# A change to a kernel

A Trainium2 kernel in raw Bass. Each change is traced through the code before it is run; then its result is given, and at the end why.

## The inputs

From the reference program:

~~~python
D_MODEL = 2048
BATCH = 1
SEQ = 256
DEPTH = 2
N_META = 16
HEAD_DIM = 64
SSM_WIDTH = D_MODEL // 2
SSM_GROUP = 16
SSM_GROUPS = SSM_WIDTH // SSM_GROUP
SSM_STATE = 64
FOX_WIDTH = D_MODEL // 4
FOX_HEADS = FOX_WIDTH // HEAD_DIM
DSA_WIDTH = D_MODEL - SSM_WIDTH - FOX_WIDTH
DSA_HEADS = DSA_WIDTH // HEAD_DIM
KV_RANK = D_MODEL // 16
IDX_HEADS = 16
IDX_DIM = 64
TOPK_MAX = 256
ROPE_THETA = 500000.0
ROT_DIM = HEAD_DIM // 4
D_FF = 11 * D_MODEL // 4
CONV_WIDTH = 3
Q_BLOCK = 128
LN_EPS = 1e-5
RMS_EPS = 1e-6
NEG_INF = -1e30
DT_MIN = 0.001
DT_MAX = 0.1
ALPHA = (2.0 * DEPTH) ** 0.25
BETA = (8.0 * DEPTH) ** -0.25
IN_SPLITS = (SSM_WIDTH, FOX_WIDTH, FOX_WIDTH, FOX_WIDTH, FOX_HEADS, DSA_WIDTH, KV_RANK,
             IDX_HEADS * IDX_DIM, IDX_DIM, IDX_HEADS)
IN_WIDTH = sum(IN_SPLITS)
SPLIT_POINTS = tuple(int(s) for s in np.cumsum(IN_SPLITS)[:-1])
GROUP_SPLIT_POINTS = (SSM_WIDTH, SSM_WIDTH + FOX_WIDTH)
kernel_name = 'hybrid_s5_fox_dsa_trunk'
~~~

The reference program's inputs, by name, type and shape:

~~~text
x: float32 [1, 256, 2048]
meta_tokens: float32 [16, 2048]
ln_in_g: float32 [2048]
ln_in_b: float32 [2048]
w_in: float32 [2, 2048, 4312]
ssm_lam_re: float32 [2, 64, 64]
ssm_lam_im: float32 [2, 64, 64]
ssm_log_dt: float32 [2, 64]
ssm_b_re: float32 [2, 64, 64, 16]
ssm_b_im: float32 [2, 64, 64, 16]
ssm_c_re: float32 [2, 64, 16, 64]
ssm_c_im: float32 [2, 64, 16, 64]
ssm_d: float32 [2, 1024]
ssm_glu_w: float32 [2, 1024, 1024]
ssm_glu_b: float32 [2, 1024]
fox_f_bias: float32 [2, 8]
kv_norm_g: float32 [2, 128]
w_kv_up: float32 [2, 128, 1024]
mix_norm_g: float32 [2, 2048]
w_out: float32 [2, 2048, 2048]
ln1_g: float32 [2, 2048]
ln1_b: float32 [2, 2048]
w_up: float32 [2, 2048, 11264]
conv_w: float32 [2, 3, 11264]
conv_b: float32 [2, 11264]
w_down: float32 [2, 5632, 2048]
ln2_g: float32 [2, 2048]
ln2_b: float32 [2, 2048]
~~~

## The kernel

This version passes the check below. Parts that the changes do not touch are left out, as marked.

~~~python
from contextlib import ExitStack
import concourse.bass as bass
import numpy as np
from concourse import mybir
F32 = mybir.dt.float32
F32R = mybir.dt.float32r
ALU = mybir.AluOpType
ACT = mybir.ActivationFunctionType
AX_X = mybir.AxisListType.X
P = 128
D_MODEL, SEQ, N_META, DEPTH = 2048, 256, 16, 2
NT = SEQ + N_META
HEAD = 64
SSM_W, GROUP, STATE = D_MODEL // 2, 16, 64
HEADS = 8
KV_RANK = 128
IDX_HEADS = 16
TOPK = min(256, SEQ // 4)
D_FF = 11 * D_MODEL // 4
ALPHA = (2.0 * DEPTH) ** 0.25
# ... lines 21 to 25 left out
TWO_PI_LOW = 6.283185
ROUND = 12582912.0
DT = D_MODEL // P
FT = D_FF // P
UT = SSM_W // P
ST = SSM_W // GROUP * STATE // P
MASK_T = 96
QT = [(s, min(MASK_T, NT - s)) for s in range(0, NT, MASK_T)]
NQ = len(QT)
KB = 4
SLOTS = 4
PHASES = {"in": (15, DT // KB, 1), "glu": (4, UT // KB, 4), "late": (2, DT // KB, 2), "gated": (8, UT // KB, 4),
          "fox": (8, 1, 1), "out": (8, 1, 8), "up": (FT, DT // KB, 2), "down": (8, FT // KB, 8)}
SPLIT = ("in", "late", "gated", "fox", "out", "up", "down")
RAMP = (8, 5)
BLOCKS_PER_LAYER = sum(g * b for g, b, _ in PHASES.values())
GROUPS_PER_LAYER = sum(g for p, (g, _, _) in PHASES.items() if p != "in")
SPLIT_PER_LAYER = sum(PHASES[p][0] * PHASES[p][1] for p in SPLIT)
def first_block(layer, phase):
    names = list(PHASES)
    return layer * BLOCKS_PER_LAYER + sum(PHASES[n][0] * PHASES[n][1] for n in names[:names.index(phase)])
def first_group(layer, phase):
    names = list(PHASES)[1:]
    return layer * GROUPS_PER_LAYER + sum(PHASES[n][0] for n in names[:names.index(phase)])
def first_split(layer, phase):
    return layer * SPLIT_PER_LAYER + sum(PHASES[n][0] * PHASES[n][1] for n in SPLIT[:SPLIT.index(phase)])
def first_low(layer, phase):
    mine = ("in",) if phase == "in" else ("late", "gated", "fox", "out", "up", "down")
# ... lines 54 to 60 stand in the diff
BLOCKS_IN = 2 * TILES_IN
WIDE = 4
WOVEN = 2 * WIDE
FIRST_BLOCKS = [0, 4, 1, 5, 2, 3, 6, 7]
AHEAD = 5
IN_ORDER = [(t, b) for b in range(2) for t in range(WIDE)] + [(t, b) for t in range(WIDE, TILES_IN) for b in range(2)]
STEPS = 2 * UT + 1
def blocks_at(step, pos):
    n = AHEAD + 7 * (step // 2) + 4 * (step % 2) + pos
    return [n] if n < BLOCKS_IN and not (step % 2 and pos == 3) else []
def tiles_before(step):
    n = AHEAD + 7 * (step // 2) + 4 * (step % 2)
    return sum(b for _, b in IN_ORDER[0:max(n, 0)])
ROPE_STEPS = {6: (0,), 7: (1, 2), 8: (3, 4), 9: (5, 6), 10: (7, 8), 13: (9,), 14: (10,), 15: (11, 12)}
ROPES = 17
LATE_ROPES = {9: 13, 10: 14, 17: 15, 18: 16}
MS_STEP = 6
KV_STEPS = {11: (0, 1), 12: (2, 3), 13: (4, 5), 14: (6, 7)}
GATE_STEP, FORMS_STEP, CUM_STEP = 8, 11, 12
SIDE = ([("rope", 0), ("ms", 0)] + [("rope", r) for r in range(1, 9)] + [("kv", t) for t in range(4)] +
        [("rope", 9), ("kv", 4), ("kv", 5), ("rope", 10), ("kv", 6), ("kv", 7), ("rope", 11), ("rope", 12)])
GELU_PARTS = {STEPS - 2: (0, UT // 2), STEPS - 1: (UT // 2, UT - 1)}
def side_bank(kind, n):
    return 2 + SIDE.index((kind, n)) % 2
CHUNKS = DT // 2
PIVOT = 4
EARLY = 6
NORM_PARTS = 1 + (DT - EARLY) // 2
SQ_DOWN = 12
SQ_PLACE = {3: 6, 4: 8, 5: 10, 6: 2, 7: 6}
LAST_T0 = (N_META - 2, N_META)
UNITS = 2 * HEADS * NQ
def unit(n):
    kind, i = n // (HEADS * NQ), n % (HEADS * NQ)
    return kind, 2 * (i // (2 * NQ)) + i % 2, i % (2 * NQ) // 2
def index_unit(n):
    return 2 * (n // (2 * NQ)) + n % 2, n % (2 * NQ) // 2
S_BANKS = (4, 5, 3)
V_BANKS = (4, 5, 7, 0, 1, 3)
Y_BANKS = (2, 2, 2, 4, 5, 6)
GATE_NORM = 3
GATED_FROM = 16
FOX_NORM = UNITS // 2 + 3
DRAIN_PARTS = {UNITS: range(0, 2), UNITS + 1: range(2, 3), UNITS + 2: range(3, 4)}
def out_banks(phase, g):
    if phase == "fox" and g == 0:
        return slice(2, 5, 2)
    first = 2 * ((g + (phase in ("fox", "out"))) % 2)
    return slice(first, first + 2, 1)
# ... lines 110 to 116 stand in the diff
PARAM = {}
_at = 0
for _name, _cols in (("lam_re", DEPTH * ST), ("lam_im", DEPTH * ST), ("log_dt", DEPTH * ST), ("powers", PW), ("ln_in_g", DT), ("ln_in_b", DT), ("ln1_g", DEPTH * DT), ("ln1_b", DEPTH * DT),
                     ("ln2_g", DEPTH * DT), ("ln2_b", DEPTH * DT), ("mix_g", DEPTH * DT),
                     ("conv", DEPTH * FT * 8), ("glu_b", DEPTH * UT),
                     ("d_skip", DEPTH * UT), ("kv_g", DEPTH), ("f_bias", DEPTH)):
    PARAM[_name] = (_at, _cols)
    _at += _cols
PARAM_COLS = _at
DECAY_COLS = PARAM["ln_in_g"][0]
def hybrid_trunk(nc, x, stream, consts, params, ssm_b, ssm_c, w_kv, out):
    with ExitStack() as ctx:
        def sem(name):
            return ctx.enter_context(nc.semaphore(name))
        base = (nc.sbuf_base + 63) // 64 * 64
        cursor = {"at": base}
        def place(name, shape, dt=F32, at=None):
            size = 4 * int(np.prod(shape[1:]))
            where = cursor["at"] if at is None else at
            t = nc.alloc_sbuf_tensor_at(name, shape, dt, offset=where)
            if at is None:
                cursor["at"] += (size + 31) // 32 * 32
            return t, where + (size + 31) // 32 * 32
        h, _ = place("h", [P, DT, NT])
        x_lo, _ = place("x_lo", [P, DT, NT], F32R, at=base)
        raw, _ = place("raw", [P, SLOTS, KB, 2 * P])
        w_hi, _ = place("w_hi", [P, SLOTS, KB, 2 * P], F32R)
        par, _ = place("par", [P, PARAM_COLS])
        ones, _ = place("ones_p", [P, P])
        rstd, _ = place("rstd", [P, NT])
        low = cursor["at"]
        x_hi, e = place("x_hi", [P, DT, NT], F32R, at=low)
        high = e
        g_both, ffn_end = place("g_both", [P, 2, FT, NT], F32R, at=high)
# ... lines 151 to 158 left out
        pivot, _ = place("pivot", [P, NT], at=e2)
        assert e <= nc.sbuf_usable_end, (e, nc.sbuf_usable_end)
        end = nc.sbuf_usable_end
        sq_first, e = place("sq_first", [P, DT, NT], at=high)
        first_pivot, _ = place("first_pivot", [P, NT], at=e)
# ... lines 164 to 167 left out
        proj, e = place("proj", [P, 36, NT], at=high)
        kv, e = place("kv", [P, 8, NT], at=e)
        y_lo = [place("gated_lo", [P, UT, NT], F32R, at=e)[0], place("attended_lo", [P, UT, NT], F32R, at=high)[0]]
        in_lo = [place("in_lo_a", [P, SLOTS // 2, KB, 2 * P], F32R, at=e)[0]]
        yssm, e = place("yssm", [P, UT, NT], at=e)
        gated_w = [place(f"gated_w{b}", [P, KB, 2 * P], F32R, at=a)[0] for b, a in enumerate(
            (high + 4 * NT * IQ0, high + 4 * NT * IQ0 + 4 * KB * 2 * P, high + 4 * NT * FV0, e))]
        wkv, e = place("wkv", [P, 1024], at=e)
        cst, e = place("cst", [P, CONST_COLS], at=e)
        ident_r, e = place("ident_r", [P, MASK_T], F32R, at=e)
        causal_r, e = place("causal_r", [P, MASK_T], F32R, at=e)
        sel_r, e = place("sel_r", [P, 2 * HEADS], F32R, at=e)
        mixer_end = e
        sq_out, _ = place("sq_out", [P, DT, NT], at=mixer_end)
        v_tok, e = place("v_tok", [P, 2, NQ, 512], at=mixer_end)
        y_tok, e = place("y_tok", [P, 2, NQ, 512], at=e)
        gate_sq, _ = place("gate_sq", [P, UT, NT], at=e - UT * NT * 4)
        work, e2 = place("work", [P, 2, NQ, NT], at=e)
        probs, e2 = place("probs", [P, 3, NT], at=e2)
        pt, e2 = place("pt", [P, 2, NQ, MASK_T], at=e2)
        relu, e2 = place("relu", [P, 4, NT], at=e2)
        dsa_bias, e = place("dsa_bias", [P, NQ, NT], F32R, at=e2)
        top8, e = place("top8", [P, NQ, 8], at=e)
        iw_tok, e = place("iw_tok", [P, NQ, 32], at=e)
        stat, e = place("stat", [P, 5, 8], at=e)
        attention_end = e
        y_at = (end - DT * NT * 4) // 32 * 32
        assert e <= y_at and w_lo_end <= y_at
        y_hi, e = place("y_hi", [P, DT, NT], F32R, at=y_at)
        b_st, e = place("b_st", [P, UT, 2, 4, GROUP], at=mixer_end)
        c_st, e = place("c_st", [P, UT, 2, 4, GROUP], at=e)
        abp, e = place("abp", [P, CH, 2, 4, 2 * GROUP], at=e)
        cap, e = place("cap", [P, 2, 2, 4, PW, 2 * GROUP], at=e)
        kexp, e = place("kexp", [P, CH, 4, 2 * GROUP], at=e)
        more_lo, e = place("in_lo_b", [P, SLOTS // 2, KB, 2 * P], F32R, at=e)
        in_lo.append(more_lo)
        abt, e = place("abt", [P, CH, 2, P], at=e)
# ... lines 205 to 211 stand in the diff
        side, e = place("side", [P, 2, NT], at=max(e, y_at + UT * NT * 4))
        cum, e = place("cum", [P, NT], F32R, at=e)
        a_re, e = place("a_re", [P, UT, 2, 4, PW], at=max(e, sq_down_end))
        a_im, e = place("a_im", [P, UT, 2, 4, PW], at=e)
        angle, e = place("angle", [P, ST, PW], at=e)
        mag, e = place("mag", [P, ST, PW], at=e)
        z_re, e = place("z_re", [P, ST], at=e)
        z_im, e = place("z_im", [P, ST], at=e)
        assert e <= end, (e, end)
        ps = ctx.enter_context(nc.psum_tensor("ps", [P, 8, 512], F32))
        def const(name, rows=P, cols=None):
            at, n = CONST[name]
            return cst[0:rows, at:at + (cols or n)]
        def rope_tile(r):
            if r < 9:
                return proj[:, IQ0 + r - 1 if r else IK, :]
            return kv[:, r - 9, :] if r < 13 else proj[:, DQ0 + r - 13, :]
        def squares_of(n):
            return (sq_down if n % 2 == 0 else sq_out) if n else sq_first
        def square_at(n, g):
            return SQ_PLACE[g] if n % 2 == 0 else 2 * g
        def squared_by(n, part):
            return 4 + NORM_PARTS * (n - 1) + part + 1
        def group_done(n, g):
            return first_group((n - 1) // 2, "out" if n % 2 else "down") + g + 3
        def w_low(phase, slot):
            if phase == "in":
# ... lines 239 to 242 left out
        def param(name, at, n=1, rows=P):
            o = PARAM[name][0] + at
            return par[0:rows, o:o + n]
# ... lines 246 to 258 left out
        turns_made, table_made, abs_made, zeroed = (sem(n) for n in ("turns_made", "table_made", "abs_made", "zeroed"))
        abp_made, abt_mm, abt_made, cap_made, k_mm, kexp_made, skip_made = (sem(n) for n in (
            "abp_made", "abt_mm", "abt_made", "cap_made", "k_mm", "kexp_made", "skip_made"))
        p_made, p_read, s_made, y_mm, y_read = (sem(n) for n in ("p_made", "p_read", "s_made", "y_mm", "y_read"))
# ... lines 263 to 282 left out
        def _(sp):
# ... lines 284 to 290 left out
            for l in range(DEPTH):
                mixer, gates, ffn = (first_block(l, p) + SLOTS for p in ("in", "glu", "late"))
                end_at = min(first_block(l + 1, "in") + SLOTS, DEPTH * BLOCKS_PER_LAYER)
                for first, last, free, count in ((mixer, gates, in_lo_made, first_low(l, "in")),
                                                 (gates, ffn, block_used, gates - SLOTS),
                                                 (ffn, end_at, lo_made, first_low(l, "late"))):
                    with sp.Fori(0, (last - first) // SLOTS) as it:
                        for b in range(SLOTS):
                            src = stream[bass.ds(it * SLOTS + (first + b), 1), :, :].rearrange("a p (k m) -> p (a k) m", k=KB)
                            sp.wait_ge(free, it * SLOTS + (count + b + 1))
                            sp.dma_start(raw[:, b, :, :], src).then_inc(w_loaded[b], 16)
            for c in range(4):
                sp.wait_ge(h_made, CHUNKS * 2 * DEPTH + 2 * (c + 1))
                sp.dma_start(out[:, 4 * c:4 * c + 4, :], h[:, 4 * c:4 * c + 4, :]).then_inc(stored, 16)
            sp.wait_ge(stored, 64)
        @block.gpsimd
        def _(pool):
            nc.gpsimd.memset(ones[:, :], 1.0).then_inc(ones_made, 1)
            for l in range(DEPTH):
                if l:
                    pool.wait_ge(mean_made, 2 * l + 1)
                else:
                    pool.wait_ge(par_loaded, 16)
                pool.dma_start(cst[:, :], consts).then_inc(mix_loaded, 16)
                pool.dma_start(wkv[:, :], w_kv[l]).then_inc(mix_loaded, 16)
                pool.dma_start(b_st[:, :, :, :, :], ssm_b[l]).then_inc(mix_loaded, 16)
                pool.dma_start(c_st[:, :, :, :, :], ssm_c[l]).then_inc(mix_loaded, 16)
                nc.gpsimd.memset(abp[:, :, :, :, :], 0.0).then_inc(zeroed, 1)
                nc.gpsimd.memset(cap[:, :, :, :, :, :], 0.0).then_inc(zeroed, 1)
# ... lines 320 to 326 stand in the diff
                return LAST_T0[0] if l == DEPTH - 1 else 0
            def products(l, phase, rhs, ready, t0=0, wide=None):
                groups, blocks, body = PHASES[phase]
                b0, g0 = first_block(l, phase), first_group(l, phase)
                s0 = first_low(l, phase)
                with ExitStack() as loop:
                    it = loop.enter_context(pe.Fori(1, groups // body)) if groups > body else 0
                    for g in range(body):
                        pe.wait_ge(psum_free, it * body + g0 + g + 1)
                        for b in range(blocks):
                            n = g * blocks + b
                            slot = (b0 + n) % SLOTS
                            pe.wait_ge(lo_made, it * (body * blocks) + (s0 + n + 1))
                            banks = out_banks(phase, g)
                            if wide:
                                wide_block(phase, slot, b, banks.start, blocks * KB, wide, ready if g == 0 else None, t0)
                            else:
                                split_block(phase, slot, b, banks, blocks * KB, rhs, ready if ready and g == 0 else None, t0)
                        if phase != "up" and g == 2:
                            pe.wait_ge(h_summed, 2 * (2 * l + (phase == "down")) + 2)
                            for k in range(2):
                                mm = pe.matmul(ps[:, 4, 0:NT], ones[:, :], hsum[:, k, :], start=k == 0, stop=k == 1)
                            mm.then_inc(pivot_made, 1)
            def split_block(phase, slot, b, banks, tiles, rhs, ready=None, t0=0, part=range(KB)):
                lo_w = w_low(phase, slot)
                for kk in part:
                    k = b * KB + kk
                    if ready and k % 2 == 0:
# ... lines 355 to 415 left out
            def layer_norm_sums(n):
                last = [(h, DT - 2), (h, DT - 1)]
                folded = [(hsum, 0), (hsum, 1)]
                for i, (part, k) in enumerate(last + folded if n % 2 else folded + last):
                    if k == DT - 2:
                        pe.wait_ge(psum_free, group_done(n, 7))
                    elif k == 0:
                        pe.wait_ge(mean_summed, n)
                    mm = pe.matmul(ps[:, 5, 0:NT], ones[:, :], part[:, k, :], start=i == 0, stop=i == 3)
                mm.then_inc(mean_made, 1)
                last = square_at(n, 7)
                for i, k in enumerate((last, last + 1, 0, 1)):
                    if i == 0:
                        pe.wait_ge(squared, squared_by(n, NORM_PARTS - 1))
                    elif i == 2:
                        pe.wait_ge(sq_summed, n + 1)
                    mm = pe.matmul(ps[:, 6, 0:NT], ones[:, :], squares_of(n)[:, k, :], start=i == 0, stop=i == 3)
                mm.then_inc(var_made, 1)
            def decay_transposes(l, m):
                pe.wait_ge(abp_made, l * UT + m + 1)
                if l * UT + m:
                    pe.wait_ge(p_read, l * UT + m)
                for i in range(2 * CH):
                    mm = pe.transpose(ps[:, 4 + i // 4, i % 4 * P:i % 4 * P + P],
                                      abp[:, i // 2, i % 2, :, :].rearrange("p e q -> p (e q)"), const("ident"))
                mm.then_inc(abt_mm, 1)
            def chunk_kernel(l, m):
                pe.wait_ge(cap_made, l * UT + m + 1)
# ... lines 444 to 450 stand in the diff
                pe.wait_ge(abt_made, l * UT + m + 1)
                if m:
                    pe.wait_ge(y_read, l * UT + m)
                for c in range(2):
                    for s in range(CH):
                        for e in range(4):
                            rows = slice(32 * e, 32 * e + 32)
                            mm = pe.matmul(ps[:, 4 + e, c * NJ:c * NJ + NJ], abt[rows, s, c, :],
                                           proj[rows, U0 + m, s * NJ:s * NJ + NJ], start=s == 0, stop=s == CH - 1)
                mm.then_inc(p_made, 1)
            def chunk_outputs(l, m):
                pe.wait_ge(skip_made, l * UT + m + 1)
                pe.wait_ge(s_made, l * UT + m + 1)
                for k in range(CH):
                    pe.matmul(ps[:, 6, k * NJ:NT], kexp[:, k, :, :].rearrange("p e q -> p (e q)"),
                              proj[:, U0 + m, 0:(CH - k) * NJ], start=k == 0, stop=False)
                for r in range(CH):
                    for c in range(2):
                        for e in range(4):
                            mm = pe.matmul(ps[32 * e:32 * e + 32, 6, r * NJ + 1:r * NJ + NJ], cap[:, m % 2, c, e, r + 1, :],
                                           states[:, e, c, 0:NJ - 1], start=False, stop=r == CH - 1 and c == 1)
                mm.then_inc(y_mm, 1)
            def in_blocks(l, blocks):
                for n in blocks:
                    if n < WOVEN:
                        if n == 0:
                            pe.wait_ge(psum_free, first_group(l, "glu") + 2)
# ... lines 478 to 488 left out
                    t0 = query_t0(l) if IQ0 <= t < IQ0 + 8 or FQ0 <= t < FQ0 + 4 else 0
# ... lines 490 to 507 left out
            def side_products(l, step, half):
# ... lines 509 to 519 left out
                if half < len(kvs):
# ... lines 521 to 523 left out
                    pe.matmul(ps[:, side_bank("kv", t), 0:NT], wkv[:, t * P:(t + 1) * P], proj[:, PADT, :],
                              start=True, stop=True).then_inc(kv_mm, 1)
            def fox_block(l, n, part=range(KB)):
                if n:
                    pe.wait_ge(psum_free, first_group(l, "fox") + n + 1)
                else:
                    pe.wait_ge(prob_made, l * UNITS + UNITS - 2)
                    pe.wait_ge(yt_made, 6 * l + NQ)
                    pe.wait_ge(ylo_made, 4 * l + 3)
                pe.wait_ge(lo_made, first_low(l, "fox") + n + 1)
                split_block("fox", (first_block(l, "fox") + n) % SLOTS, 0, out_banks("fox", n), KB,
                            lambda k: (y_hi[:, UT + k, :], y_lo[1][:, k, :]), None, query_t0(l), part)
            def late_half(l, n):
                g, b = n // 8, n // 2 % 4
                if n % 8 == 0:
                    pe.wait_ge(psum_free, first_group(l, "late") + 2 * g + 1)
                pe.wait_ge(lo_made, first_low(l, "late") + n // 2 + 1)
                split_block("late", (first_block(l, "late") + n // 2) % SLOTS, b, out_banks("late", 0), DT, x_parts, None, query_t0(l),
                            range(2 * (n % 2), 2 * (n % 2) + 2))
            def gated_half(l, n):
                g, b = n // 4, n // 2 % 2
                if n % 4 == 0:
                    pe.wait_ge(psum_free, first_group(l, "gated") + g + 2)
                pe.wait_ge(lo_made, first_low(l, "gated") + n // 2 + 1)
                split_block("gated", (first_block(l, "gated") + n // 2) % SLOTS, b, out_banks("gated", 0), UT, lambda k: (y_hi[:, k, :], y_lo[0][:, k, :]),
                            (lambda k: (ylo_made, 4 * l + k // 4 + 1)) if n < 4 else None, query_t0(l),
                            range(2 * (n % 2), 2 * (n % 2) + 2))
            def late_rope(l, r):
                pe.wait_ge(roped, l * ROPES + r)
                if r == 13:
                    pe.wait_ge(glu_sd, l + 1)
                pe.wait_ge(psum_free, first_group(l, "late") + (r - 13) // 2 + 1 + 2)
                pe.matmul(ps[:, rope_bank(r), 0:NT], const("perm"), rope_tile(r), start=True, stop=True).then_inc(rot_made, 1)
            def score_pair(l, n):
                kind, hd, q = unit(n)
                qs, qn = QT[q]
                ke = qs + qn
                heads = [(hd, ps[0:qn, S_BANKS[n % 3], 0:ke]), (hd + 1, ps[0:qn, S_BANKS[(n + 1) % 3], 0:ke])]
                if n >= 2:
                    pe.wait_ge(prob_made, l * 48 + n - 1)
                if n == 2:
                    pe.wait_ge(psum_free, first_group(l, "late") + 2)
                query, key = (proj[:, FQ0 + hd // 2, qs:ke], proj[:, FK0 + hd // 2, 0:ke]) if kind == 0 else (
                    proj[:, DQ0 + hd // 2, qs:ke], kv[:, hd // 2, 0:ke])
                for d, s in heads:
                    rows = slice(HEAD * (d % 2), HEAD * (d % 2) + HEAD)
                    pe.matmul(s, query[rows, :], key[rows, :], start=True, stop=False)
                if kind == 0:
                    for d, s in heads:
                        rows = slice(HEAD * (d % 2), HEAD * (d % 2) + HEAD)
                        pe.matmul(s, sel_r[rows, HEADS + d:HEADS + d + 1].to_broadcast([HEAD, qn]), cum[rows, 0:ke],
                                  start=False, stop=False)
                for d, s in heads:
                    if kind == 0:
                        mm = pe.matmul(s[:, qs:ke], ident_r[0:qn, 0:qn], causal_r[0:qn, 0:qn], start=False, stop=True)
                    else:
                        mm = pe.matmul(s, ident_r[0:qn, 0:qn], dsa_bias[0:qn, q, 0:ke], start=False, stop=True)
                    mm.then_inc(score_made, 1)
            def prob_transposes(l, n):
                q = unit(n)[2]
                qs, qn = QT[q]
# ... lines 585 to 587 left out
                for c in range(q + 1):
                    ks, kn = QT[c]
                    at = (q - c) * MASK_T
# ... lines 591 to 603 left out
            def transpose_values(l, kind):
                for n in range(kind * NQ, (kind + 1) * NQ):
                    ks, kn = QT[n % NQ]
                    for t in range(4):
                        src = proj[:, FV0 + t, ks:ks + kn] if n < NQ else kv[:, 4 + t, ks:ks + kn]
                        mm = pe.transpose(ps[0:kn, V_BANKS[n], t * P:t * P + P], src, const("ident"))
                    mm.then_inc(vt_made, 1)
            def index_scores(l, n):
# ... lines 612 to 616 left out
                pe.matmul(ps[0:qn, 4 + n % 4, 0:qs + qn], proj[b, IQ0 + j // 2, qs:qs + qn],
                          proj[b, IK, 0:qs + qn], start=True, stop=True).then_inc(idx_mm, 1)
            def gate_half(l, i):
# ... lines 620 to 624 left out
                for kk in range(2 * part, 2 * part + 2):
                    for j in range(2):
                        k = n % 2 * KB + kk
                        mm = pe.matmul(ps[:, 2 * (g % 2) + j, 0:NT], raw[:, n % SLOTS, kk, j * P:j * P + P],
                                       proj[:, U0 + k, :], start=k == 0, stop=k == UT - 1)
                if part:
                    mm.then_inc(block_used, 1)
            def output_transposes(l, kind, q):
# ... lines 633 to 637 left out
                for t in range(4):
                    mm = pe.transpose(ps[:, Y_BANKS[n], t * MASK_T:t * MASK_T + qn],
# ... lines 640 to 643 left out
            for l in range(DEPTH):
# ... lines 645 to 647 left out
                pe.wait_ge(zeroed, 3 * (l + 1) + (2 if l == DEPTH - 1 else 0))
# ... lines 649 to 674 left out
                for q, (qs, qn) in enumerate(QT):
                    mm = pe.transpose(ps[0:qn, 2, 32 * q:32 * q + 24], proj[0:24, FFIW, qs:qs + qn], const("ident", 24, 24))
# ... lines 677 to 730 left out
                products(l, "down", lambda k: (g_hi[:, k, :], g_lo[:, k, :]), lambda k: (g_made, FT * l + k + 2),
                         LAST_T0[1] if l == DEPTH - 1 else 0, (lambda k: g_both[:, :, k, :]) if l == DEPTH - 1 else None)
                layer_norm_sums(ln + 1)
        @block.scalar
        def _(act):
            def cast(l, phase, n, loop=0):
# ... lines 737 to 741 left out
                act.activation(w_hi[:, slot, :, :], raw[:, slot, :, :], ACT.Copy).then_inc(hi_made, 1)
            def layer_norm(n, gain, shift, following=None):
# ... lines 744 to 755 left out
                for c in range(CHUNKS):
                    act.wait_ge(scaled, CHUNKS * n + c + 1)
                    for k in range(2 * c, 2 * c + 2):
                        last = act.activation(h[:, k, :], h[:, k, :], ACT.Identity, bias=param(shift[0], shift[1] + k),
                                              scale=param(gain[0], gain[1] + k))
                    last.then_inc(h_made, 1)
                    if n < 2 * DEPTH:
                        act.wait_ge(h_made, CHUNKS * n + c + 1)
                        act.activation(x_hi[:, 2 * c:2 * c + 2, :], h[:, 2 * c:2 * c + 2, :], ACT.Copy).then_inc(xhi_made, 1)
# ... lines 765 to 785 left out
            layer_norm(0, ("ln_in_g", 0), ("ln_in_b", 0), (0, "in"))
            for l in range(DEPTH):
                ln = 2 * l + 1
                def read_tile(n):
                    t = IN_ORDER[n][0]
                    bank = t if t < WIDE else t % 2
                    act.wait_ge(block_used, first_block(l, "in") + (n + 1 if n >= WOVEN else 6 if n < 6 else 8))
                    dst, src = proj[:, t, :], ps[:, bank, 0:NT]
                    if t < U0 + UT:
                        dst = dst.rearrange("p (r j) -> p r j", r=CH)
                        src = src.rearrange("p (j r) -> p r j", r=CH)
                    if t == FFIW:
                        for half in range(2):
                            act.activation(proj[64 * half:64 * half + 64, IK, :], ps[64:P, bank, 0:NT], ACT.Copy)
                    if l == DEPTH - 1 and (IQ0 <= t < IQ0 + 8 or FQ0 <= t < FQ0 + 4):
                        dst, src = dst[:, LAST_T0[0]:NT], src[:, LAST_T0[0]:NT]
                    act.activation(dst, src, ACT.Copy, scale=SCALE if FQ0 <= t < FQ0 + 4 else 1.0).then_inc(in_read, 1)
                def wave_table(m):
                    n = l * UT + m
                    act.wait_ge(turns_made, n + 1)
                    if n:
                        act.wait_ge(s_made, n)
                    tr = turns[:, 0, :, :]
                    act.activation(turns[:, 1, :, :], tr, ACT.Abs).then_inc(abs_made, 1)
                    act.activation(table[:, 1, :, :], tr, ACT.Sin, scale=TWO_PI_LOW)
                    act.activation(table[:, 2, :, :], tr, ACT.Sin, scale=-TWO_PI_LOW)
                    act.activation(table[:, 3, :, :], tr, ACT.Sin, scale=TWO_PI_LOW)
                    act.wait_ge(abs_made, n + 1)
# ... lines 814 to 826 stand in the diff
                    act.activation(proj[:, U0 + m, :].rearrange("p (j r) -> p r j", r=CH), ps[:, 6, 0:NT].rearrange("p (r j) -> p r j", r=CH),
                                   ACT.Copy).then_inc(y_read, 1)
                for n in range(2 * SLOTS, AHEAD + SLOTS):
                    cast(l, "in", n)
                def gelu(first, last):
                    act.wait_ge(y_read, UT * l + last)
                    u = proj[:, U0 + first:U0 + last, :]
                    act.activation(u, u, ACT.Gelu_apprx_tanh).then_inc(gelu_made, 1)
                def read_fox_values():
                    for n in range(NQ):
                        kn = QT[n][1]
                        act.wait_ge(vt_made, 6 * l + n + 1)
                        act.activation(v_tok[0:kn, 0, n, :], ps[0:kn, V_BANKS[n], :], ACT.Copy).then_inc(fox_v_made, 1)
                for step in range(STEPS):
                    m = step // 2
                    if step in GELU_PARTS:
                        gelu(*GELU_PARTS[step])
                    if step == STEPS - 1:
                        read_fox_values()
                    if step == MS_STEP + 1:
                        act.wait_ge(ckv_ms, l + 1)
                        act.activation(rstd[:, :], ps[:, side_bank("ms", 0), 0:NT], ACT.Sqrt, bias=RMS_EPS, scale=1.0 / KV_RANK).then_inc(ckv_sd, 1)
                    if step == GATE_STEP:
                        act.wait_ge(f_neg, l + 1)
                        act.activation(fgate[:, 1, :], fgate[:, 1, :], ACT.Exp).then_inc(f_exp, 1)
                        act.wait_ge(f_exp, l + 1)
                        act.activation(fgate[:, 1, :], fgate[:, 1, :], ACT.Ln, bias=1.0).then_inc(f_ln, 1)
                    kvs = KV_STEPS.get(step, ())
                    for i in range(4):
                        if i % 2 == 0 and kvs:
                            t = kvs[i // 2]
                            act.wait_ge(kv_mm, l * 8 + t + 1)
                            act.activation(kv[:, t, :], ps[:, side_bank("kv", t), 0:NT], ACT.Copy).then_inc(kv_made, 1)
# ... lines 860 to 925 left out
                def high_part(c):
# ... lines 927 to 930 left out
                    src = yssm[:, 4 * c:4 * c + 4, :] if c < 2 else proj[:, 4 * c - 8:4 * c - 4, :]
                    act.activation(y_hi[:, 4 * c:4 * c + 4, :], src, ACT.Copy).then_inc(yhi_made, 1)
                for n in range(UNITS + 3):
# ... lines 934 to 941 left out
                    if n in (7, 15):
                        g = n // 8
                        act.wait_ge(block_used, first_block(l, "late") + 4 * (g + 1))
                        t = slice(LAST_T0[0] if l == DEPTH - 1 else 0, NT)
                        act.activation(proj[:, DQ0 + 2 * g:DQ0 + 2 * g + 2, t], ps[:, 0:2, t], ACT.Copy, scale=SCALE).then_inc(psum_free, 1)
                    if 2 <= n < UNITS // 2 + 2:
# ... lines 948 to 953 left out
                        act.activation(pt[0:MASK_T, m % 2, 0:q + 1, 0:qn],
                                       ps[0:MASK_T, 6, 0:NQ * MASK_T].rearrange("p (c t) -> p c t", c=NQ)[:, 0:q + 1, 0:qn],
                                       ACT.Copy).then_inc(pt_made, 1)
                    if n >= 3:
# ... lines 958 to 962 left out
                        act.activation(y_tok[0:qn, kind, q, hd * HEAD:(hd + 1) * HEAD], ps[0:qn, 7, 0:HEAD], ACT.Copy,
# ... lines 964 to 992 left out
                def convolve(g, odd, i=0):
# ... lines 994 to 999 left out
                    act.activation(cpar[:, odd, :], src, ACT.Copy).then_inc(cpar_made, 1)
# ... lines 1001 to 1026 left out
                for n in range(4, 8 * blocks):
                    cast(l, "down", n)
                    if l + 1 < DEPTH and n == 6:
                        time_steps(l + 1)
                    if l + 1 < DEPTH and n == blocks + 4:
# ... lines 1032 to 1036 left out
                if l + 1 < DEPTH:
                    for n in range(SLOTS):
                        cast(l + 1, "in", n)
                layer_norm(ln + 1, ("ln2_g", l * DT), ("ln2_b", l * DT), (l + 1, "in") if l + 1 < DEPTH else None)
        @block.vector
        def _(dve):
# ... lines 1043 to 1114 left out
            def layer_norm(n, low_parts=None):
# ... lines 1116 to 1147 left out
                if n == 2 * DEPTH:
# ... lines 1149 to 1177 left out
            def residual(l, phase, g):
# ... lines 1179 to 1181 left out
                t0 = LAST_T0[phase == "down"] if l == DEPTH - 1 else 0
# ... lines 1183 to 1203 left out
                sums["before"] = mark(dve.tensor_tensor(h2, h2, spread(pivot[:, :], 2), ALU.add))
# ... lines 1205 to 1213 left out
            def after_down(l, g):
                bank = 2 * (g % 2)
                dve.wait_ge(block_used, first_block(l, "down") + PHASES["down"][1] * (g + 1))
                h2, t0 = h[:, 2 * g:2 * g + 2, :], LAST_T0[1] if l == DEPTH - 1 else 0
# ... lines 1218 to 1233 left out
            def turns_of(l, m):
# ... lines 1235 to 1237 left out
                mark(dve.tensor_tensor(turns[:, 0, :, :], angle[:, 4 * m:4 * m + 4, CH:PW].to_broadcast([P, 4, NJ]),
                                       spread(const("time")[:, NT // 2 - NJ // 2:NT // 2 + NJ // 2], 4), ALU.mult))
                dve.tensor_tensor(decay[:, :, :], mag[:, 4 * m:4 * m + 4, CH:PW].to_broadcast([P, 4, 2 * NJ]),
                                  spread(const("later"), 4), ALU.mult)
# ... lines 1242 to 1249 left out
            def input_terms(m):
                re, im = a_re[:, m, :, :, CH - 1::-1], a_im[:, m, :, :, CH - 1::-1]
                one, two = terms[:, 0, :, 0:CH, :], terms[:, 1, :, 0:CH, :]
                dve.tensor_tensor(one, tripled(b_st[:, m, :, :, :].rearrange("p c e q -> p (c e) q"), CH, 2),
                                  tripled(re.rearrange("p c e k -> p (c e) k"), GROUP, 3), ALU.mult)
                for c in range(2):
                    last = dve.tensor_tensor(two[:, 4 * c:4 * c + 4, :, :], tripled(b_st[:, m, 1 - c, :, :], CH, 2),
                                             tripled(im[:, c, :, :], GROUP, 3), ALU.mult)
                mark(last)
            def input_powers(l, m):
                n = l * UT + m
                dve.wait_ge(zeroed, 3 * (l + 1))
# ... lines 1262 to 1264 left out
                for half in range(2):
                    rows = slice(64 * half, 64 * half + 64)
                    last = dve.tensor_tensor(
                        abp[rows, :, :, :, GROUP * half:GROUP * half + GROUP].rearrange("p s c e q -> p (c e) s q"),
                        terms[rows, 0, :, 0:CH, :], terms[rows, 1, :, 0:CH, :], ALU.subtract)
                last.then_inc(abp_made, 1)
            def output_terms(l, m):
# ... lines 1272 to 1274 left out
                for c in range(2):
                    last = dve.tensor_tensor(terms[:, 1, 4 * c:4 * c + 4, :, :], tripled(c_st[:, m, 1 - c, :, :], PW, 2),
                                             tripled(a_im[:, m, c, :, :], GROUP, 3), ALU.mult)
                mark(last)
            def output_powers(l, m):
# ... lines 1280 to 1283 left out
                for half in range(2):
                    rows = slice(64 * half, 64 * half + 64)
                    last = dve.tensor_tensor(
                        cap[rows, m % 2, :, :, :, GROUP * half:GROUP * half + GROUP].rearrange("p c e k q -> p (c e) k q"),
                        terms[rows, 0, :, :, :], terms[rows, 1, :, :, :], ALU.add)
                last.then_inc(cap_made, 1)
            def kernel_skip(l, m):
                n = l * UT + m
                dve.wait_ge(kexp_made, n + 1)
                dve.scalar_tensor_tensor(out=kexp[:, 0, :, :], in0=const("ident").rearrange("p (e q) -> p e q", e=4),
                                         scalar=param("d_skip", n), in1=kexp[:, 0, :, :], op0=ALU.mult, op1=ALU.add).then_inc(skip_made, 1)
            t1, t2, z = (rot[:, c, :, :, :] for c in range(3))
            def turn_sums(l, m):
                n = l * UT + m
                sums = ps[:, 4:8, 0:2 * NJ].rearrange("p e (c j) -> p e c j", c=2)
# ... lines 1299 to 1302 left out
            def scan_sums(l, m):
# ... lines 1304 to 1306 left out
                mark(dve.tensor_tensor_scan(z.rearrange("p e c j -> p (e c j)"), decay[:, :, :].rearrange("p e j -> p (e j)"),
# ... lines 1308 to 1312 left out
            def make_states(l, m):
# ... lines 1314 to 1317 left out
                dve.tensor_tensor(states[:, :, :, :], t1, t2, ALU.add).then_inc(s_made, 1)
# ... lines 1319 to 1377 left out
            for l in range(DEPTH):
# ... lines 1379 to 1383 left out
                def scale_outputs(first, last):
                    count = last - first
                    one, two, three = (t.rearrange("p a b t -> p (a b t)")[:, 0:4 * count * GROUP].rearrange(
                        "p (u e q) -> p u e q", u=count, e=4) for t in (t1, t2, z))
                    zr, zi = (tripled(z[:, 4 * first:4 * last].rearrange("p (u e) -> p u e", e=4), GROUP, 3) for z in (z_re, z_im))
                    c_re, c_im = c_st[:, first:last, 0, :, :], c_st[:, first:last, 1, :, :]
# ... lines 1390 to 1406 left out
                def side_work(step, half):
# ... lines 1408 to 1412 left out
                    if step == MS_STEP and half == 0:
                        dve.wait_ge(in_read, l * TILES_IN + FFIW + 1)
                        dve.tensor_tensor(side[:, 1, :], proj[:, CKV, :], proj[:, CKV, :], ALU.mult).then_inc(ckv_sq, 1)
                    if step == MS_STEP + 1 and half == 1:
# ... lines 1417 to 1419 left out
                        dve.scalar_tensor_tensor(out=proj[:, PADT, :], in0=proj[:, CKV, :], scalar=param("kv_g", l), in1=rstd[:, :],
                                                 op0=ALU.mult, op1=ALU.mult).then_inc(ckv_normed, 1)
                    if step == GATE_STEP and half == 0:
                        mark(dve.tensor_scalar(fx, proj[0:8, FFIW, :], param("f_bias", l, rows=8), None, ALU.add))
                        after()
                        dve.scalar_tensor_tensor(out=fe, in0=fx, scalar=-1.0, in1=fx, op0=ALU.mult, op1=ALU.min).then_inc(f_neg, 1)
                    if step == FORMS_STEP and half == 1:
                        mark(dve.tensor_scalar(cum[:, :], const("time"), 0.0, None, ALU.mult))
                        mark(dve.tensor_copy(ident_r[:, :], const("ident", cols=MASK_T)))
                        mark(dve.tensor_copy(causal_r[:, :], const("causal")))
                        mark(dve.tensor_copy(sel_r[:, :], const("sel")))
# ... lines 1431 to 1445 left out
                for step in range(STEPS):
# ... lines 1447 to 1463 left out
                    else:
# ... lines 1465 to 1476 left out
                        if step in (1, 3):
                            dve.wait_ge(s_made, l * UT + m + 1)
# ... lines 1479 to 1482 left out
                for q, (qs, qn) in enumerate(QT):
                    last = dve.tensor_scalar(iw_tok[0:qn, q, 0:24], ps[0:qn, 2, 32 * q:32 * q + 24], IDX_HEADS ** -0.5, None,
                                             ALU.mult)
                last.then_inc(iw_made, 1)
# ... lines 1487 to 1491 left out
                def gate_apply(g):
                    dve.wait_ge(psum_free, first_group(l, "glu") + g + 3)
                    y2 = yssm[:, 2 * g:2 * g + 2, :]
                    dve.tensor_tensor(y2, y2, proj[:, U0 + 2 * g:U0 + 2 * g + 2, :], ALU.mult).then_inc(glu_made, 1)
# ... lines 1496 to 1521 left out
                for q, (qs, qn) in enumerate(QT):
                    d = work[0:qn, 0, q, qs:qs + qn]
                    marks.append(mark(dve.tensor_tensor(d, d, const("causal", qn, qn), ALU.add)))
# ... lines 1525 to 1532 left out
                def sparse_bias():
# ... lines 1534 to 1537 left out
                    for q, (qs, qn) in enumerate(QT):
# ... lines 1539 to 1541 left out
                        last = dve.scalar_tensor_tensor(out=dsa_bias[0:qn, q, qs:qs + qn], in0=work[0:qn, 1, q, qs:qs + qn],
                                                        scalar=-NEG, in1=const("causal", qn, qn), op0=ALU.mult, op1=ALU.add)
                    last.then_inc(bias_made, 1)
# ... lines 1545 to 1552 left out
                def output_read(kind, q):
# ... lines 1554 to 1556 left out
                    for t in range(4):
                        last = dve.tensor_scalar(proj[:, 4 * kind + t, qs:qs + qn], ps[:, Y_BANKS[n], t * MASK_T:t * MASK_T + qn],
                                                 param("mix_g", l * DT + UT + 4 * kind + t), None, ALU.mult)
                        if t == 3:
                            last.then_inc(yt_made, 1)
                def low_y(c):
                    dve.wait_ge(yhi_made, 4 * l + c + 1)
                    src = yssm[:, 4 * c:4 * c + 4, :] if c < 2 else proj[:, 4 * c - 8:4 * c - 4, :]
                    dve.tensor_tensor(y_lo[c // 2][:, 4 * (c % 2):4 * (c % 2) + 4, :], src, y_hi[:, 4 * c:4 * c + 4, :].bitcast(F32),
                                      ALU.subtract).then_inc(ylo_made, 1)
                for n in range(UNITS + 2):
# ... lines 1568 to 1572 left out
                    if n >= 2:
# ... lines 1574 to 1576 left out
                        if m >= UNITS // 2:
                            dve.wait_ge(ptr_made, l * UNITS + m + 1)
                            dve.wait_ge(o_made, l * UNITS + m - 1)
                            dve.tensor_copy(pt[0:MASK_T, m % 2, 0:q + 1, 0:qn],
                                            ps[0:MASK_T, 6, 0:NQ * MASK_T].rearrange("p (c t) -> p c t", c=NQ)[:, 0:q + 1, 0:qn]
# ... lines 1582 to 1598 left out
                    if GATE_NORM + 4 <= n < GATE_NORM + 8:
                        for k in range(2 * (n - GATE_NORM - 4), 2 * (n - GATE_NORM - 4) + 2):
                            last = dve.scalar_tensor_tensor(out=yssm[:, k, :], in0=yssm[:, k, :], scalar=param("mix_g", l * DT + k),
                                                            in1=rstd[:, :], op0=ALU.mult, op1=ALU.mult)
                        if k % 4 == 3:
                            last.then_inc(ymul, 1)
# ... lines 1605 to 1661 left out
                def convolve(g, odd, i=0):
# ... lines 1663 to 1665 left out
                    for tap in (1, 2):
                        if tap == 2:
                            dve.wait_ge(conv1_made, i * 2 + 2 * n + 2)
                        for j in range(2):
                            last = dve.scalar_tensor_tensor(
# ... lines 1671 to 1673 left out
                            if tap == 1:
                                last.then_inc(conv1_made, 1)
                    last.then_inc(psum_free, 1)
# ... lines 1677 to 1701 left out
                for g in range(8):
                    for n in range(4, blocks + 4):
                        if g * blocks + n < 8 * blocks:
                            low_part(l, "down", g * blocks + n)
                        if l + 1 < DEPTH and g == 0 and n == 8:
                            decay_angles(l + 1)
                        if l + 1 < DEPTH and g == 1 and n == 8:
# ... lines 1709 to 1725 left out
                layer_norm(ln + 1, (l + 1, "in") if l + 1 < DEPTH else None)
# ... lines 1727 to 1739 left out
def constants():
    c = np.zeros((P, CONST_COLS), np.float32)
    def put(name, a):
        at, n = CONST[name]
# ... lines 1744 to 1761 left out
    put("causal", np.where(np.arange(MASK_T)[None, :] <= np.arange(MASK_T)[:, None], 0.0, NEG))
    sel = np.zeros((P, 2 * HEADS))
    put("later", np.tile(np.arange(2 * NJ) % NJ > 0, (P, 1)))
    for part in (slice(r, r + HEADS) for r in (0, 32, 64, 96)):
        sel[part] = np.concatenate([np.eye(HEADS), -np.eye(HEADS)], 1)
    put("sel", sel)
    return c
def lay_out(i):
# ... lines 1770 to 1772 left out
    for l in range(DEPTH):
        w = i["w_in"][l]
        at = np.cumsum([0, 1024, 512, 512, 512, 8, 512, 128, 1024, 64, 16])
# ... lines 1776 to 1798 left out
    put("conv", taps.reshape(DEPTH, 4, 2, FT, P).transpose(4, 0, 3, 1, 2).reshape(P, -1))
    for name in ("lam_re", "lam_im"):
        put(name, i["ssm_" + name].reshape(DEPTH, ST, 2, STATE).transpose(2, 3, 0, 1).reshape(P, -1))
    put("log_dt", np.broadcast_to(i["ssm_log_dt"].reshape(DEPTH, ST, 2, 1), (DEPTH, ST, 2, STATE)
                                  ).transpose(2, 3, 0, 1).reshape(P, -1))
    def states_first(a, axes):
        return np.stack([x.reshape(DEPTH, UT, 4, 2, *x.shape[2:]).transpose(axes) for x in a], 4).reshape(DEPTH, P, UT, 2, 4, GROUP)
# ... lines 1806 to 1820 left out
~~~

## The check

Each version is built for the chip and then run in the instruction-level simulator with its race detector on. The run must end, and the outputs must be finite and agree with the reference within bounds. A version can fail by a data race, a semaphore race, a deadlock, NaN or inf, wrong values, a read of memory that it has not written, or a refusal by the build. The simulator fills memory that was never written with NaN and refuses most reads of bytes that still belong to an earlier tile. The race detector takes semaphore waits and drains, with what follows from them, as order. Queue order serves between TensorE's matmuls and transposes, except in the row-tile case below; on another engine it does not order a compute instruction's write after an earlier compute instruction's read, whatever the distance. It also counts as data races, when nothing orders them, two engines on one PSUM bank and 32-partition quadrant, reads included; two matmuls from different row tiles of one tiling mode into one bank and quadrant; and two Pool instructions in which different Q7 cores both read or both write the same 16 partitions, the cores being counted from each operand's start partition. A wait on an engine's compute instruction covers its earlier compute instructions. Most reads of SBUF or PSUM bytes last written under another tensor's name are refused, padding included.

## Change 1, to the kernel above

~~~diff
--- before.py
+++ after.py
@@ -54,7 +54,7 @@
     size = {p: PHASES[p][0] * PHASES[p][1] for p in mine}
     return layer * sum(size.values()) + sum(size[p] for p in mine[:mine.index(phase)])
 U0, CKV, FFIW, IQ0, FK0, FV0, FQ0, DQ0, IK, PADT = 0, 8, 9, 10, 18, 22, 26, 30, 34, 35
-CH = 4
+CH = 2
 NJ = NT // CH
 PW = CH + 1
 TILES_IN = 2 * PHASES["in"][0]
@@ -110,7 +110,7 @@
 CONST = {}
 _at = 0
 for _name, _cols in (("ident", P), ("ones", P), ("perm", P), ("rope_c", NT), ("rope_s", NT), ("time", NT),
-                     ("causal", MASK_T), ("sel", 2 * HEADS), ("later", NT // 2)):
+                     ("causal", MASK_T), ("sel", 2 * HEADS), ("later", 2 * NJ)):
     CONST[_name] = (_at, _cols)
     _at += _cols
 CONST_COLS = _at
@@ -205,7 +205,7 @@
         terms, e = place("terms", [P, 2, 8, PW, GROUP], at=e)
         table, e = place("table", [P, 4, 4, NJ], at=e)
         turns, e = place("turns", [P, 2, 4, NJ], at=e)
-        decay, e = place("decay", [P, 4, 2 * NJ], at=e)
+        decay, _ = place("decay", [P, 4, 2 * NJ], at=high + 4 * NT * DQ0)
         states, e = place("states", [P, 4, 2, NJ], at=e)
         rot, e = place("rot", [P, 3, 4, 2, NJ], at=e)
         fgate, e = place("fgate", [8, 2, NT], at=e)
@@ -320,7 +320,7 @@
                 nc.gpsimd.memset(kexp[:, :, :, :], 0.0).then_inc(zeroed, 1)
                 if l == DEPTH - 1:
                     nc.gpsimd.memset(proj[:, IQ0:IQ0 + 8, 0:LAST_T0[0]], 0.0).then_inc(zeroed, 1)
-                    nc.gpsimd.memset(proj[:, FQ0:FQ0 + 8, 0:LAST_T0[0]], 0.0).then_inc(zeroed, 1)
+                    nc.gpsimd.memset(proj[:, FQ0:FQ0 + 4, 0:LAST_T0[0]], 0.0).then_inc(zeroed, 1)
         @block.tensor
         def _(pe):
             def query_t0(l):
@@ -444,7 +444,7 @@
                 pe.wait_ge(p_read, l * UT + m + 1)
                 for c in range(2):
                     for e in range(4):
-                        mm = pe.matmul(ps[32 * e:32 * e + 32, 6, 0:P], abp[:, CH - 1, c, e, :],
+                        mm = pe.matmul(ps[32 * e:32 * e + 32, 6, 0:32 * CH], abp[:, CH - 1, c, e, :],
                                        cap[:, m % 2, c, e, 0:CH, :].rearrange("p k q -> p (k q)"), start=c == 0, stop=c == 1)
                 mm.then_inc(k_mm, 1)
             def chunk_sums(l, m):
@@ -814,13 +814,13 @@
                     act.activation(table[:, 0, :, :], turns[:, 1, :, :], ACT.Sin, bias=HALF_PI, scale=-TWO_PI_LOW).then_inc(table_made, 1)
                 def read_transposes(m):
                     act.wait_ge(abt_mm, l * UT + m + 1)
-                    act.activation(abt[:, :, :, :].rearrange("p s c q -> p (s c q)").rearrange("p (b t) -> p b t", b=2), ps[:, 4:6, :],
+                    act.activation(abt[:, :, :, :].rearrange("p s c q -> p (s c q)"), ps[:, 4, 0:2 * CH * P],
                                    ACT.Copy).then_inc(abt_made, 1)
                 def read_kernel(m):
                     act.wait_ge(k_mm, l * UT + m + 1)
                     for e in range(4):
                         rows = slice(32 * e, 32 * e + 32)
-                        last = act.activation(kexp[rows, :, e, :], ps[rows, 6, 0:P].rearrange("p (k q) -> p k q", k=CH), ACT.Copy)
+                        last = act.activation(kexp[rows, :, e, :], ps[rows, 6, 0:32 * CH].rearrange("p (k q) -> p k q", k=CH), ACT.Copy)
                     last.then_inc(kexp_made, 1)
                 def read_outputs(m):
                     act.wait_ge(y_mm, l * UT + m + 1)
~~~

### Trace

1. The hunks, in order.
- `CH = 2`: `NJ` goes from 68 to 136 and `PW` from 5 to 3. This resizes `abp`, `cap`, `kexp`, `abt`, `terms`, `table`, `turns`, `decay`, `states`, `rot`, `a_re`, `a_im`, `angle`, `mag`, the `powers` parameter and the PSUM ranges of the chunk matmuls.
- Constant `later`: 136 columns become `2 * NJ` = 272.
- `decay` moves to `high + 4 * NT * DQ0`, inside `proj`, and no longer advances `e`.
- The last-layer Pool memset shrinks from `FQ0:FQ0 + 8` to `FQ0:FQ0 + 4`. The `zeroed` count is unchanged.
- `chunk_kernel` writes bank 6, columns `0:32 * CH` = 0:64.
- `read_transposes` reads bank 4 alone, columns 0:512.
- `read_kernel` reads bank 6, columns 0:64.

2. PSUM shapes with NJ = 136.
- `decay_transposes`: i = 0..3 gives bank `4 + i // 4` = 4, columns 0, 128, 256 and 384. The reader takes 0:512 into `abt`, which holds 2·2·128 = 512 floats. These match.
- `chunk_kernel`: the moving operand `cap[..., 0:CH, :]` is 2·32 = 64 columns, the output is 64, and `read_kernel` views 64 as k = 2 by q = 32. These match too.
- `chunk_sums`: banks 4..7, columns 0:136 and 136:272, inside one bank. For c = 1, `start=True` clears the bank's bits after c = 0 has finished accumulating. The Trainium skill, PSUM — Partial Sum Buffer, states that such a matmul clears bits and keeps data, so the c = 0 sums survive.
- `chunk_outputs`: k = 0 writes 0:272 with start, k = 1 writes 136:272 from `proj[..., 0:136]`. The state terms write 1:136 and 137:272 from 135 columns of `states`. Every width agrees.

3. Semaphores. Each changed function still increments once per (l, m): `abt_mm`, `abt_made`, `k_mm`, `kexp_made`. The Pool issues 3 memsets per layer and 2 more on the last, 8 in all. The PE wait `3 * (l + 1) + 2` is 8 for l = 1 and 3 for l = 0. Bank 5 is now touched less, so no new bank pairing arises from `read_transposes`.

4. The constant `later`. `put("later", np.tile(np.arange(2 * NJ) % NJ > 0, ...))` gives 272 columns, equal to the new width. The `time` slice is 136 − 68 : 136 + 68, which is 136 columns, as `turns` needs.

5. Space, per partition, from `mixer_end`.
- Shrinking: `abp` 2048 (−2048), `cap` 6144 (−4096), `kexp` 1024 (−1024), `abt` 2048 (−2048), `terms` 3072 (−2048), and `decay` leaves the chain (−2176). Total −13440.
- Growing: `table` 8704 (+4352), `turns` 4352 (+2176), `states` 4352 (+2176), `rot` 13056 (+6528). Total +15232.
- Net +1792. `cst` adds 544 to `mixer_end`, and `par` shrinks by 8 bytes before padding.
- The tail `a_re`, `a_im`, `angle`, `mag` shrinks by 512 + 512 + 256 + 256 = 1536.
`side` sits at `max(e, y_at + UT * NT * 4)`. `sbuf_usable_end`, lines 151 to 158 and lines 164 to 167 are not printed, so the slack under `assert e <= y_at` and `assert e <= end` cannot be formed. Growth is small.

6. `scale_outputs` uses `t1`, `t2`, `z` as scratch of `4 * count * GROUP` floats. Each now holds 4·2·136 = 1088 floats, up from 544, so the slice still fits.

7. The new place of `decay`. Its size is 4·272·4 = 4352 bytes, exactly four `proj` rows of 1088 bytes: tiles 30..33, the DQ tiles. IK at 34 is not touched. Does anything write or read those tiles during the scan? `TILES_IN` = 30, so `read_tile` writes tiles 0..29 and IK only. `rope_tile` reaches `DQ0` only for r ≥ 13, and `ROPE_STEPS` stops at 12. `turns_of` writes the whole of `decay` on the DVE before `scan_sums` reads it under the same name. The Pool memset over these tiles is removed, so it cannot race with `decay`.

8. Is the first `decay` write of a layer ordered after earlier users of those bytes? They lie at offset 32640 from `high`, inside `g_both` and beyond `sq_first` (17408 bytes). For l = 1 the last readers are the "down" matmuls of layer 0, which `after_down` awaits with `dve.wait_ge(block_used, first_block(l, "down") + ...)` before the layer norm. The call site of `turns_of` is left out.

9. Later writes into DQ. The ACT drain at `n in (7, 15)` writes `proj[:, DQ0 + 2 * g:DQ0 + 2 * g + 2, t]` after `block_used` of the late blocks. The PE issues those after `chunk_outputs`, which waited on `s_made` from the DVE, and that wait covers the earlier scan reads. The write after read is closed by `pe.wait_ge(s_made, l * UT + m + 1)`.

10. Which columns does that drain cover? `t = slice(LAST_T0[0] if l == DEPTH - 1 else 0, NT)`.
- l = 0: columns 0:272 of tiles 30, 31 and then 32, 33. Every byte returns to the name `proj`.
- l = 1: columns 14:272 only. Columns 0:14 of tiles 30..33 were formerly covered by the memset over `FQ0:FQ0 + 8` = 26..33. The new memset covers 26..29. The last printed writer of those 56 bytes per tile is `turns_of(1, 7)`, under the name `decay`.

11. Who reads those columns in layer 1? `late_rope` issues `pe.matmul(ps[:, rope_bank(r), 0:NT], const("perm"), rope_tile(r), ...)`, and for r = 13 `rope_tile` returns `proj[:, DQ0 + 0, :]`, all 272 columns. It waits on `psum_free` from the drain, so it is ordered, but columns 0:14 were last written as `decay`. The check refuses most reads of bytes last written under another tensor's name. The DVE rope code, which might also touch these tiles, is left out; it works from the result of this matmul, signalled by `rot_made`. The diff adds no new write over those columns.

12. A second reader follows: `score_pair` for kind 1 with q = 0 reads `proj[:, DQ0 + hd // 2, qs:ke]` = columns 0:96. The values there would be finite decay factors rather than NaN, but the refusal at step 11 is met earlier.

13. Numerics. The recurrence is parametrised by `CH` throughout the printed lines: `angle[..., CH:PW]`, `a_re[..., CH - 1::-1]`, `cap[..., r + 1, :]` with r + 1 ≤ 2 < PW. `mag · later` stays at or below the decay magnitude. The filling of `powers` is left out.

14. Weighing. A build refusal for space is possible but cannot be shown, since the growth is about 2 KiB against an unseen slack. No race or semaphore miscount appears in the printed lines. The fault that holds on every schedule is in the last layer: the rope matmul for r = 13 reads `proj` tile 30, columns 0:14, which still hold bytes written as `decay`, because the drain skips them. The run should stop there with a refused read.

Verdict before the run: it reads memory that it has not written, or goes out of bounds (chance of passing: 6 in 100).

### Result

The version read memory that it had not written, or went out of bounds.

~~~text
RuntimeError: Attempt to read data for sbuf tensor proj_70 (id: 27) accessed memory that's potentially conflicting with
  - decay_108 (line 136, 
~~~

## Trying a fix

Steps 10 and 11 found it: `proj_70` is the tensor read and `decay_108` the owner; the message is cut, so tile and columns stay unconfirmed. Layer 1 needs zeros in columns 0:14 of DQ tiles 30 to 33 after the last scan; a Pool memset at layer start would precede it.

~~~diff
--- before.py
+++ after.py
@@ -944,4 +944,7 @@
                         act.wait_ge(block_used, first_block(l, "late") + 4 * (g + 1))
                         t = slice(LAST_T0[0] if l == DEPTH - 1 else 0, NT)
+                        if l == DEPTH - 1:
+                            act.activation(proj[:, DQ0 + 2 * g:DQ0 + 2 * g + 2, 0:LAST_T0[0]],
+                                           ps[:, 0:2, LAST_T0[0]:2 * LAST_T0[0]], ACT.Copy, scale=0.0)
                         act.activation(proj[:, DQ0 + 2 * g:DQ0 + 2 * g + 2, t], ps[:, 0:2, t], ACT.Copy, scale=SCALE).then_inc(psum_free, 1)
                     if 2 <= n < UNITS // 2 + 2:
~~~

The new activation restores the zeros under `proj` after `block_used`, behind every scan, and the following `psum_free` increment covers it before `late_rope` reads. Its PSUM source, columns 14:28, holds finite late sums from the same awaited group. No count or space changes. The remaining risk is a second fault in left-out lines, such as the first `decay` write of a layer racing with an earlier user of those bytes. Chance of passing: 77 in 100.

The patched version passed the check.

The run confirms that writing columns 0:14 of DQ tiles 30 to 33 under `proj` clears the refusal; it names no reader, and the patched version was not run on a chip. The patch cures the fault, as real zeros land after the scans. It gives up nothing of the change, but adds one activation to each of the two last-layer drains. The vector engine could write the zeros instead, given a wait on its last scan before the write and a wait on the write before the rope matmul.

## Why change 1 failed

The rule that decides is the check's: most reads of bytes last written under another tensor's name are refused. Before the change two things protected these lines: `decay` lay in the chain, clear of `proj`, and the last-layer memset over `FQ0:FQ0 + 8` left zeros under `proj` where the drain does not write. The reader is likely the `late_rope` matmul for r = 13.

On a chip (not run) the read is ordered and would fetch `decay` values as queries of tokens 0..13, which the last layer skips; whether they reach `out` rests on left-out lines.

The trace in hindsight. Steps 10 and 11 decided it, and they hold. The result settles step 5's open doubt: the build found space. Step 11 rested on the left-out DVE rope code not rewriting columns 0:14 first, and step 8 on the left-out call site of `turns_of`; the message shows only that some `proj` read met `decay` bytes. Step 13's numerics were not confirmed by the failing run, but the patched version passed with them.

To carry over. When a scratch tensor is moved into another tensor's bytes, whether or not a memset over them is narrowed, list per layer the columns each later writer covers under the original name and compare them with the widest later read, especially where the last layer writes only a column subrange.
